# A change to a kernel

A Trainium2 kernel in Tile for eight cores. Each change is traced through the code before it is run; then its result is given, and at the end why.

## The reference

~~~python
import math
import jax
import jax.numpy as jnp
from jax import lax
import numpy as np
D_MODEL = 1024
BATCH = 1
SEQ = 512
DEPTH = 1
MEM_LEN = 256
POOL_WIDTH = D_MODEL // 2
POOL_WINDOWS = (2, 4, 8, 16)
POOL_GROUPS = len(POOL_WINDOWS)
POOL_GROUP_WIDTH = POOL_WIDTH // POOL_GROUPS
DIFF_HEADS = 4
DIFF_HEAD_DIM = 64
DIFF_V_DIM = 2 * DIFF_HEAD_DIM
Q_WIDTH = DIFF_HEADS * 2 * DIFF_HEAD_DIM
ATTN_WIDTH = DIFF_HEADS * DIFF_V_DIM
MIX_WIDTH = POOL_WIDTH + ATTN_WIDTH
IN_PROJ_WIDTH = POOL_WIDTH + 2 * Q_WIDTH + ATTN_WIDTH + MIX_WIDTH
Q_BLOCK = 128
ROPE_THETA = 10000.0
CROSS_HEADS = 4
CROSS_HEAD_DIM = D_MODEL // CROSS_HEADS
D_FF = 4 * D_MODEL
NORM_EPS = 1e-6
NEG_BIG = -1e30
kernel_name = "hybrid_pool_diffattn_gated_block"
def rms_norm(x, g):
    xf = x.astype(jnp.float32)
    y = xf * lax.rsqrt(jnp.mean(xf * xf, axis=-1, keepdims=True) + NORM_EPS)
    return (y * g.astype(jnp.float32)).astype(x.dtype)
def lambda_init_fn(layer_idx):
    return 0.8 - 0.6 * math.exp(-0.3 * layer_idx)
def apply_rope(t):
    S = t.shape[1]
    dh = t.shape[-1]
    inv_freq = ROPE_THETA ** (-jnp.arange(0, dh, 2, dtype=jnp.float32) / dh)
    ang = jnp.arange(S, dtype=jnp.float32)[:, None] * inv_freq[None, :]
    cos = jnp.cos(ang)[None, :, None, None, :].astype(t.dtype)
    sin = jnp.sin(ang)[None, :, None, None, :].astype(t.dtype)
    t1, t2 = jnp.split(t, 2, axis=-1)
    return jnp.concatenate([t1 * cos - t2 * sin, t2 * cos + t1 * sin], axis=-1)
def causal_multiscale_pool(u, w_pool, pool_scale):
    B, S, _ = u.shape
    ug = u.reshape(B, S, POOL_GROUPS, POOL_GROUP_WIDTH)
    pos = jnp.arange(S)
    outs = []
    for g, w in enumerate(POOL_WINDOWS):
        xg = ug[:, :, g].astype(jnp.float32)
        c = jnp.cumsum(xg, axis=1)
        lag = jnp.pad(c, ((0, 0), (w, 0), (0, 0)))[:, :S]
        cnt = jnp.minimum(pos + 1, w).astype(jnp.float32)[None, :, None]
        outs.append((c - lag) / cnt - xg)
    z = jnp.stack(outs, axis=2).astype(u.dtype)
    y = jnp.einsum('bsgc,gcd->bsgd', z, w_pool).reshape(B, S, POOL_WIDTH)
    return y * pool_scale
def diff_attention(q, k, v, lam):
    B, S, H, _, Dh = q.shape
    E = v.shape[-1]
    nb = S // Q_BLOCK
    scale = Dh ** -0.5
    qb = q.reshape(B, nb, Q_BLOCK, H, 2, Dh).transpose(1, 0, 2, 3, 4, 5)
    kpos = jnp.arange(S)
    def one_block(args):
        q_blk, i = args
        qpos = i * Q_BLOCK + jnp.arange(Q_BLOCK)
        s = jnp.einsum('bqhcd,bkhcd->bhcqk', q_blk, k,
                       preferred_element_type=jnp.float32) * scale
        mask = kpos[None, :] <= qpos[:, None]
        p = jax.nn.softmax(jnp.where(mask, s, NEG_BIG), axis=-1)
        a = p[:, :, 0] - lam * p[:, :, 1]
        return jnp.einsum('bhqk,bkhe->bqhe', a.astype(v.dtype), v)
    o = lax.map(one_block, (qb, jnp.arange(nb)))
    return o.transpose(1, 0, 2, 3, 4).reshape(B, S, H, E)
def memory_cross_attention(h, mem_n, w_cq, w_ckv, w_co):
    B, S, _ = h.shape
    M = mem_n.shape[1]
    q = (h @ w_cq).reshape(B, S, CROSS_HEADS, CROSS_HEAD_DIM)
    kv = (mem_n @ w_ckv).reshape(B, M, 2, CROSS_HEADS, CROSS_HEAD_DIM)
    k, v = kv[:, :, 0], kv[:, :, 1]
    s = jnp.einsum('bshd,bmhd->bhsm', q, k,
                   preferred_element_type=jnp.float32) * CROSS_HEAD_DIM ** -0.5
    p = jax.nn.softmax(s, axis=-1).astype(v.dtype)
    o = jnp.einsum('bhsm,bmhd->bshd', p, v).reshape(B, S, D_MODEL)
    return o @ w_co
def setup_float32(seed: int = 0) -> dict:
    key = jax.random.key(0)
    ks = jax.random.split(key, 24)
    f32 = jnp.float32
    def nrm(k, shape, scale):
        return jax.random.normal(k, shape, f32) * scale
    def gain(k, shape):
        return 1.0 + 0.02 * jax.random.normal(k, shape, f32)
    L = DEPTH
    return {
        "x": jax.random.normal(ks[0], (BATCH, SEQ, D_MODEL), f32),
        "mem": jax.random.normal(ks[1], (BATCH, MEM_LEN, D_MODEL), f32),
        "g_mix": gain(ks[2], (L, D_MODEL)),
        "w_in": nrm(ks[3], (L, D_MODEL, IN_PROJ_WIDTH), D_MODEL ** -0.5),
        "w_pool": nrm(ks[4], (L, POOL_GROUPS, POOL_GROUP_WIDTH, POOL_GROUP_WIDTH), POOL_GROUP_WIDTH ** -0.5),
        "pool_scale": gain(ks[5], (L, POOL_WIDTH)),
        "lambda_q1": nrm(ks[6], (L, DIFF_HEAD_DIM), 0.1),
        "lambda_k1": nrm(ks[7], (L, DIFF_HEAD_DIM), 0.1),
        "lambda_q2": nrm(ks[8], (L, DIFF_HEAD_DIM), 0.1),
        "lambda_k2": nrm(ks[9], (L, DIFF_HEAD_DIM), 0.1),
        "g_subln": gain(ks[10], (L, DIFF_V_DIM)),
        "w_out": nrm(ks[11], (L, MIX_WIDTH, D_MODEL), MIX_WIDTH ** -0.5),
        "g_cross": gain(ks[12], (L, D_MODEL)),
        "g_mem": gain(ks[13], (L, D_MODEL)),
        "w_cq": nrm(ks[14], (L, D_MODEL, D_MODEL), D_MODEL ** -0.5),
        "w_ckv": nrm(ks[15], (L, D_MODEL, 2 * D_MODEL), D_MODEL ** -0.5),
        "w_co": nrm(ks[16], (L, D_MODEL, D_MODEL), D_MODEL ** -0.5),
        "g_mlp": gain(ks[17], (L, D_MODEL)),
        "w_up": nrm(ks[18], (L, D_MODEL, D_FF), D_MODEL ** -0.5),
        "w_down": nrm(ks[19], (L, D_FF, D_MODEL), D_FF ** -0.5),
        "g_final": gain(ks[20], (D_MODEL,)),
    }
def reference_float32(x, mem, g_mix, w_in, w_pool, pool_scale, lambda_q1, lambda_k1,
              lambda_q2, lambda_k2, g_subln, w_out, g_cross, g_mem, w_cq, w_ckv,
              w_co, g_mlp, w_up, w_down, g_final):
    B, S, _ = x.shape
    splits = [POOL_WIDTH, POOL_WIDTH + Q_WIDTH, POOL_WIDTH + 2 * Q_WIDTH,
              POOL_WIDTH + 2 * Q_WIDTH + ATTN_WIDTH]
    for l in range(DEPTH):
        lam_init = lambda_init_fn(l)
        h = rms_norm(x, g_mix[l])
        proj = h @ w_in[l]
        u, q, k, v, gate_logits = jnp.split(proj, splits, axis=-1)
        y_pool = causal_multiscale_pool(u, w_pool[l], pool_scale[l])
        q = apply_rope(q.reshape(B, S, DIFF_HEADS, 2, DIFF_HEAD_DIM))
        k = apply_rope(k.reshape(B, S, DIFF_HEADS, 2, DIFF_HEAD_DIM))
        v = v.reshape(B, S, DIFF_HEADS, DIFF_V_DIM)
        lam = (jnp.exp(jnp.sum(lambda_q1[l].astype(jnp.float32) * lambda_k1[l].astype(jnp.float32)))
               - jnp.exp(jnp.sum(lambda_q2[l].astype(jnp.float32) * lambda_k2[l].astype(jnp.float32)))
               + lam_init)
        o = diff_attention(q, k, v, lam)
        o = rms_norm(o, g_subln[l]) * (1.0 - lam_init)
        y_attn = o.reshape(B, S, ATTN_WIDTH)
        gates = jax.nn.sigmoid(gate_logits.astype(jnp.float32)).astype(x.dtype)
        mixed = jnp.concatenate([y_pool, y_attn], axis=-1) * gates
        x = x + mixed @ w_out[l]
        hc = rms_norm(x, g_cross[l])
        mem_n = rms_norm(mem, g_mem[l])
        x = x + memory_cross_attention(hc, mem_n, w_cq[l], w_ckv[l], w_co[l])
        hm = rms_norm(x, g_mlp[l])
        x = x + jnp.square(jax.nn.relu(hm @ w_up[l])) @ w_down[l]
    return rms_norm(x, g_final)
_drawn_inputs = setup_float32
def setup_float32(seed=0):
    import zlib
    import numpy as np
    out = dict(_drawn_inputs(seed))
    spreads = {}
    factors = {'g_mix': 4.334,
     'pool_scale': 8.0,
     'lambda_q1': 6.903,
     'lambda_k2': 8.0,
     'g_subln': 24.222,
     'g_cross': 8.0,
     'g_mem': 8.0,
     'g_mlp': 12.853,
     'g_final': 8.795}
    for name, (base, spread) in spreads.items():
        noise = np.random.default_rng([zlib.crc32(name.encode()), seed]).standard_normal(out[name].shape)
        drawn = base * np.exp(spread * noise) if base else spread * noise
        out[name] = jnp.asarray(drawn.astype(out[name].dtype))
    for name, factor in factors.items():
        out[name] = (out[name] * factor).astype(out[name].dtype)
    return out
def setup_inputs():
    return {k: jnp.asarray(v).astype(jnp.bfloat16) for k, v in setup_float32(0).items()}
def reference(**inputs):
    out = reference_float32(**{k: v.astype(jnp.float32) for k, v in inputs.items()})
    return jax.tree.map(lambda v: v.astype(jnp.bfloat16), out)
~~~

## The kernel

This version passes the check below. Parts that the changes do not touch are left out, as marked.

~~~python
import numpy as np
import ml_dtypes
import concourse.bass as bass
from concourse import mybir
from concourse.libnrt import PhysicalAddress, get_dma_mask_from_physical, logical_to_physical_core_id
from concourse.kernels.custom_comms.operand import DstId, remote_transfer
BF = mybir.dt.bfloat16
F32 = mybir.dt.float32
F32R = mybir.dt.float32r
F16 = mybir.dt.float16
ACTF = mybir.ActivationFunctionType
ALU = mybir.AluOpType
AX = mybir.AxisListType
POOL_WINDOWS = (2, 4, 8, 16)
ARMS = 256
NEG = -1e30
def input_shard_spec():
    return {
        "mem": (None, "core_a", None),
        "w_out": (None, None, None),
        "w_up": (None, None, ("core_b", "hbm")),
        "w_down": (None, ("core_b", "hbm"), None),
    }
def _order(r):
    return [r, 3 - r, 1 - r, 2 + r]
def _tables():
# ... lines 27 to 49 left out
        def blk(tb, sb):
            t = tb * 128 + i[:, None]
            s = sb * 128 + i[None, :]
            cnt = np.minimum(s + 1, w)
            m = np.where((t <= s) & (t > s - w), 1.0 / cnt, 0.0)
            return m - (t == s)
# ... lines 56 to 64 left out
def _mask_engines(src, dst, taken, n):
    free = get_dma_mask_from_physical(src, dst) & ~taken
    es = [e for e in range(16) if free >> e & 1][:n]
    assert len(es) == n
    return sum(1 << e for e in es)
def _peers(arm):
    rank = arm.logical % 8
    base = arm.logical - rank
    phys = [logical_to_physical_core_id(base + k, arm.node_id_4 & 1, trn_type="TRN2") for k in range(8)]
    assert phys[rank] == arm.pa.phys
    return rank, phys
def _xfer(phys_src, phys_dst, engines, sem, src, dst):
    pa = PhysicalAddress.from_phys(phys_dst)
    return remote_transfer(
        dst_ids=[DstId(rid=pa.rid, pnc=pa.pnc)],
        dma_engine_mask=engines,
        remote_sem=sem.sem,
        src=src,
        dst=dst,
    )
def kernel(tc, ins, outs):
# ... lines 86 to 94 left out
    EPS = 1e-6
    groups = [list(range(8))]
    pool_eng = [mybir.EngineType.Pool]
    import contextlib
    with contextlib.ExitStack() as st:
        sb = st.enter_context(tc.tile_pool(name="sb", bufs=1))
        wk_pool = st.enter_context(tc.tile_pool(name="wk", bufs=2))
        ps = st.enter_context(tc.tile_pool(name="ps", bufs=1, space=bass.MemoryType.PSUM))
        def big(name):
            return ps.tile([128, 512], F32, name=name, tag="big", bufs=4)
        def tpt(name, shape, dt=BF):
            return ps.tile(shape, dt, name=name, tag="tp", bufs=2)
        def mark():
            return len(nc.cur_bb.bb.instructions)
        def in_order(lo, engines):
            last = {}
            for i in nc.cur_bb.bb.instructions[lo:]:
                if i.engine not in engines:
                    continue
                if i.engine in last:
                    tc.add_manual_dep(i, last[i.engine].name, mybir.DependencyInfo(
                        mybir.DependencyClass.NoSync, mybir.DependencyReason.DATA), reason="program order")
                last[i.engine] = i
        lo1 = mark()
        wz = sb.tile([128, 512], BF, name="wz")
        nc.vector.memset(wz[:], 1.0)
        pk1 = sb.tile([128, 256], BF, name="pk1")
        ident, perm = pk1[:, 0:128], pk1[:, 128:256]
        gr0 = sb.tile([8, 128], BF, name="gr0")
        xab = [sb.tile([128, 2, 1024], BF, name=f"xab{a}", tag=f"xt{a}") for a in range(2)]
        xoff, head = {}, {}
        def xload(b, eng=nc.sync):
            eng.dma_start(out=xab[b // 2][:, b % 2, :], in_=x_d[0, 128 * b:128 * b + 128, :])
        def offsets(eng):
            ep = eng.partition_id()
            head[eng] = ep % 4
            er = ep // 4
            xoff[eng] = [er, 1 - er, 1 - er, er]
        xload(0)
        xload(1)
        xload(2)
        pid = nc.sync.partition_id()
        offsets(nc.vector)
        nc.scalar.dma_start(out=pk1[:], in_=pk1_d[:, :])
        nc.scalar.dma_start(out=gr0[:], in_=ins["g_mix"].rearrange("o (c p) -> (o c) p", p=128))
        nc.scalar.preload_act_table_set("natural_log_exp_and_others")
        offsets(nc.scalar)
        def warm(n, after=None):
            dm = tpt("dm", [128, 512], F32)
            with (tc.issue_after(after) if after is not None else contextlib.nullcontext()):
                for _ in range(n):
                    nc.tensor.matmul(dm[:], wz[:, 0:128], wz[:], start=True, stop=True)
        warm(6)
        gr = sb.tile([24, 128], BF, name="gr")
        sr = sb.tile([2, 128], BF, name="sr")
        h = pid % 4
        r = pid // 4
        wbf = sb.tile([128, 4, 8, 128], BF, name="wbf", tag="wbf")
        def win_slice(t, col):
            nc.sync.dma_start(out=t, in_=win_d[:, bass.ds(h * 128 + col, 128)].rearrange("(c p) f -> p c f", p=128))
        win_slice(wbf[:, 0], 1024)
        xload(3)
        win_slice(wbf[:, 1], 512)
        rope = sb.tile([128, 1024], F16, name="rope", tag="rope")
        nc.sync.dma_start(out=rope[:], in_=rope_d[bass.ds(pid, 1), :, :].rearrange("o p f -> (o p) f"))
        maskt = sb.tile([128, 384], BF, name="maskt")
        nc.sync.dma_start(out=maskt[:], in_=mask_d[bass.ds(pid, 1), :, :].rearrange("o p f -> (o p) f"))
        lamv = sb.tile([128, 4, 64], BF, name="lamv")
        for k, nm in enumerate(("lambda_q1", "lambda_k1", "lambda_q2", "lambda_k2")):
            nc.sync.dma_start(out=lamv[:, k, :], in_=ins[nm][:, :].to_broadcast([128, 64]))
        def gain(k, nm):
            nc.sync.dma_start(out=gr[8 * k:8 * k + 8, :], in_=ins[nm].rearrange("o (c p) -> (o c) p", p=128))
        wv = sb.tile([128, 8, 128], BF, name="wvv")
        win_slice(wv[:], 1536)
        nc.sync.dma_start(out=sr[0:1, :], in_=ins["pool_scale"][:, bass.ds(h * 128, 128)])
        nc.sync.dma_start(out=sr[1:2, :], in_=ins["g_subln"][:, :])
        wu = sb.tile([128, 8, 128], BF, name="wuu")
        win_slice(wu[:], 0)
        gain(0, "g_mem")
        memt = sb.tile([128, 1024], BF, name="memt")
        nc.sync.dma_start(out=memt[:], in_=mem_d[0])
        gain(1, "g_cross")
        win_slice(wbf[:, 2], 2560)
        gain(2, "g_mlp")
        win_slice(wbf[:, 3], 2048)
        band16 = sb.tile([128, 304], F16, name="band16")
        nc.sync.dma_start(out=band16[:], in_=band_d[bass.ds(pid, 1), :, :].rearrange("o p f -> (o p) f"))
        wpool = sb.tile([128, 128], BF, name="wpool")
        nc.sync.dma_start(out=wpool[:], in_=ins["w_pool"][0, bass.ds(h, 1), :, :].rearrange("o p f -> (o p) f"))
        wo = sb.tile([128, 2, 1024], BF, name="wo")
        for k in range(2):
            nc.sync.dma_start(out=wo[:, k, :], in_=ins["w_out"][0, bass.ds(h * 128 + 512 * k, 128), :])
        wckv = sb.tile([128, 8, 512], BF, name="wckv", tag="wbf")
        for k in range(2):
            nc.sync.dma_start(out=wckv[:, :, 256 * k:256 * k + 256],
                              in_=ins["w_ckv"][0, :, bass.ds(h * 256 + 1024 * k, 256)].rearrange("(c p) f -> p c f", p=128))
        hl, hb, hr = pid % 2, (pid // 2) % 2, pid // 6
        xo = sb.tile([64, 1024], BF, name="xo")
        nc.sync.dma_start(out=xo[:], in_=x_d[0, bass.ds(nc.s_assert_within(hl * 64 + (r + hb * 3 - hr * 2) * 128, 0, 448, skip_runtime_bounds_check_because="the block index of eight core ids is 0, 3, 1 or 2"), 64), :])
        wcq = sb.tile([128, 8, 1024], BF, name="wcq")
        wco = sb.tile([128, 8, 1024], BF, name="wco")
        wup = sb.tile([128, 8, 1024], BF, name="wup")
        gfin = sb.tile([128, 256], BF, name="gfin")
        bulk = lambda t, src, ks, n=2: [nc.sync.dma_start(out=t[:, k:k + n, :], in_=src.rearrange("(c p) f -> p c f", p=128)[:, k:k + n, :]) for k in ks]
        bulk(wcq, ins["w_cq"][0], (0, 2, 4, 6))
        bulk(wco, ins["w_co"][0], (0,), 1)
        kvall = sb.tile([128, 8, 512], BF, name="kvall")
        r1 = sb.tile([96, 4, 512], BF, name="r1")
        h2 = sb.tile([128, 4, 8, 64], BF, name="h2")
        r3 = sb.tile([128, 2, 3, 256], BF, name="r3")
        finb = sb.tile([128, 2, 2, 1024], BF, name="fin")
        nc.gpsimd.memset(finb[:], 0.0)
        cc = st.enter_context(tc.collective(
            replica_groups=groups, shared_outs=[kvall[:], r1[:], h2[:], r3[:], finb[:]], sems=15))
        s_kv, s_r1, s_h2 = cc.sems[:3]
        s_e3 = [cc.sems[3 + 2 * h:5 + 2 * h] for h in range(2)]
        s_fin = [cc.sems[7 + 4 * h:11 + 4 * h] for h in range(2)]
        pkr = sb.tile([128, 256], F32R, name="pkr")
        ident_r, perm_r = pkr[:, 0:128], pkr[:, 128:256]
        def cast(eng, dst, w):
            (nc.scalar.copy if eng == "a" else nc.vector.tensor_copy if eng == "v" else nc.gpsimd.tensor_copy)(dst, w)
            return dst
        ones_r = sb.tile([128, 128], F32R, name="ones_r")
        nc.vector.tensor_copy(ones_r[:], wz[:, 0:128])
        ones_b = sb.tile([128, 1], BF, name="ones_b")
        nc.vector.memset(ones_b[:], 1.0)
        gT0 = sb.tile([128, 8], F32, name="gT0")
        gT = sb.tile([128, 24], F32, name="gT")
        gps = tpt("gps", [128, 8])
        nc.tensor.transpose(gps[:], gr0[:], ident[0:8, 0:8])
        nc.vector.tensor_copy(gT0[:], gps[:])
        scl2 = sb.tile([128, 2], F32, name="scl2")
        def gcol(k, n):
            t = gT0[:] if k == 0 else gT[:, 8 * k - 8:8 * k]
            return t.unsqueeze(2).to_broadcast([128, 8, n])
        eps_t = sb.tile([128, 1], F32, name="eps_t")
        nc.vector.memset(eps_t[:], EPS)
        def rsqrt(dst, v, scale):
            ln = wk_pool.tile([128, 4], F32, name="ln")
            n = dst.shape[1]
            nc.scalar.activation(ln[:, 0:n], v, ACTF.Ln, bias=eps_t[:], scale=scale)
            nc.scalar.activation(dst, ln[:, 0:n], ACTF.Exp, scale=-0.5)
        ss = sb.tile([128, 4], F32, name="ss")
        rs32 = sb.tile([128, 4], F32, name="rs32")
        rsr = sb.tile([128, 4], F32R, name="rsr")
        rs4 = sb.tile([128, 4], F32, name="rs4")
        xT = sb.tile([128, 2, 8, 2, 128], F32R, name="xT", tag="xT")
        xtp = [ps.tile([128, 8, 128], BF, name=f"xtp{p}", tag="big", bufs=4) for p in range(4)]
        def xcol(eng, b, lo, hi):
            return xT[:, b // 2, lo:hi, bass.ds(xoff[eng][b], 1), :].rearrange("p c o k -> p c (o k)")
        def square(b):
            junk = sb.tile([128, 1024], BF, name="junk", tag="junk")
            nc.scalar.activation(junk[:], xab[b // 2][:, b % 2, :], ACTF.Square,
                                 accum_out=ss[:, bass.ds(2 * xoff[nc.scalar][b] + b // 2, 1)])
        wkq = sb.tile([128, 2, 8, 128], F32R, name="wkq", tag="wkq")
        wk, wq = wkq[:, 0], wkq[:, 1]
        for b in range(4):
            xta = ps.tile([128, 3, 128], BF, name=f"xta{b}", tag=f"res{b % 2}")
            for c in range(8):
                t = xta[:, c, :] if c < 3 else xtp[b][:, c, :]
                nc.tensor.transpose(t, xab[b // 2][:, b % 2, c * 128:c * 128 + 128], ident)
            if b == 0:
                square(0)
# ... lines 258 to 267 left out
        cast("p", wq, wbf[:, 1])
        kps = [big(f"kps{j}") for j in range(2)]
        kCS = sb.tile([128, 2, 2, 256], F32R, name="kCS", tag="kCS")
        qps = big("qps")
        kr = big("kr")
        def halves(t):
            return t.rearrange("p (a b k) -> p a b k", a=2, b=2)
        def krope(j):
            for cs in range(2):
                nc.vector.tensor_tensor(kCS[:, j, cs, :].rearrange("p (a k) -> p a k", a=2),
                                        kps[j][:, 0:256].rearrange("p (a k) -> p a k", a=2),
                                        halves(rope[:, 512 * cs:512 * cs + 512])[:, :, j, :], op=ALU.mult)
# ... lines 280 to 291 left out
        rbc = sb.tile([128, 512], F32, name="rbc")
        nc.scalar.copy(rbc[:], rb_ps[:])
        for j in range(2):
            for cs in range(2):
                nc.tensor.matmul(halves(kr[:])[:, :, j, :], (ident_r, perm_r)[cs], kCS[:, j, cs, :],
                                 start=(j == 0 and cs == 0), stop=(cs == 1), skip_group_check=True)
        qC = sb.tile([128, 256], F32R, name="qC", tag="qC")
        qS = sb.tile([128, 256], F32R, name="qS", tag="qS")
        nc.vector.tensor_tensor(qC[:], qps[:, 0:256], rope[:, 0:256], op=ALU.mult)
        nc.vector.tensor_tensor(qS[:], qps[:, 0:256], rope[:, 512:768], op=ALU.mult)
        qr = big("qr")
        nc.tensor.matmul(qr[:, 0:256], ident_r, qC[:], start=True, stop=False)
        nc.tensor.matmul(qr[:, 0:256], perm_r, qS[:], start=False, stop=True)
        scB = [big(f"scB{c}") for c in range(2)]
        for c in range(2):
            vB = scB[c][:].rearrange("p (a b k) -> p a b k", a=2, b=2)[:, :, 1, :]
            nc.tensor.matmul(vB, ident, bass_view_mask(maskt, 0, 2), start=True, stop=False, skip_group_check=True)
        kT = sb.tile([128, 512], F32R, name="kT")
        nc.vector.tensor_tensor(kT[:], kr[:], rbc[:], op=ALU.mult)
        nc.vector.tensor_scalar(rs4[:], rs32[:], 0.125, None, op0=ALU.mult)
        qT = sb.tile([128, 256], F32R, name="qT")
        nc.scalar.copy(qT[:], qr[:, 0:256])
        lj = sb.tile([128, 2, 64], F32, name="lj")
        nc.vector.tensor_tensor(lj[:], lamv[:].rearrange("p (a b) d -> p a b d", b=2)[:, :, 0, :],
                                lamv[:].rearrange("p (a b) d -> p a b d", b=2)[:, :, 1, :], op=ALU.mult)
        ls = sb.tile([128, 2], F32, name="ls")
        nc.vector.tensor_reduce(ls[:], lj[:], axis=AX.X, op=ALU.add)
        le = sb.tile([128, 2], F32, name="le")
        nc.scalar.activation(le[:], ls[:], ACTF.Exp)
        mx = sb.tile([128, 4], F32, name="mx")
        nb = sb.tile([128, 4], F32, name="nb")
        sm = sb.tile([128, 4], F32, name="sm")
        pA = [sb.tile([128, 256], BF, name=f"pA{c}") for c in range(2)]
        pB = [sb.tile([128, 512], BF, name=f"pB{c}") for c in range(2)]
# ... lines 326 to 335 left out
        lam = sb.tile([128, 1], F32, name="lam")
        nlam = sb.tile([128, 1], F32, name="nlam")
# ... lines 338 to 346 left out
        wuv = sb.tile([128, 8, 256], F32R, name="wuv")
        cast("p", wuv[:, :, 128:256], wv[:])
        cast("p", wuv[:, :, 0:128], wu[:])
        wg = [sb.tile([128, 8, 128], F32R, name=f"wg{s}", tag=f"wg{s}") for s in range(2)]
        for s in range(2):
            cast("p", wg[s][:], wbf[:, 2 + s])
        uv = sb.tile([128, 4, 256], F32R, name="uv")
        uvb = [ps.tile([128, 512], F32, name="uvb0", tag="res1"), big("uvb1")]
        gb = ps.tile([128, 512], F32, name="gb", tag="res0")
        gt = sb.tile([128, 512], F32, name="gt")
        rec = sb.tile([128, 4], F32, name="rec")
        cf = sb.tile([128, 2], F32, name="cf")
        aT = sb.tile([128, 6, 128], F32R, name="aT")
        def uvmm(p):
            b, q = uvb[p // 2], p % 2
            for c in range(8):
                nc.tensor.matmul(b[:, 256 * q:256 * q + 256], xT[:, p % 2, c, p // 2, :], wuv[:, c, :],
                                 start=(c == 0 and q == 0), stop=(c == 7), skip_group_check=True)
        def uvev(p):
            nc.scalar.mul(uv[:, p, :], uvb[p // 2][:, 256 * (p % 2):256 * (p % 2) + 256], rs32[:, p:p + 1])
        def gate(s):
            for c in range(8):
                nc.tensor.matmul(gb[:, 256 * s:256 * s + 256], wg[s][:, c, :], xT[:, :, c, 0, :], start=(c == 0 and s == 0),
                                 stop=(c == 7), skip_group_check=True)
        def gate1(s):
            g = gt[:, 256 * s:256 * s + 256]
            nc.vector.scalar_tensor_tensor(g, gb[:, 256 * s:256 * s + 256], -1.0, rbc[:, 0:256], op0=ALU.mult, op1=ALU.mult)
        att = [None, None]
        def weigh(s):
            pp, n = ((pA, 256), (pB, 512))[s]
            a = sb.tile([128, n], BF, name=f"a{s}", tag="aB" if s else "aA")
            dg = sb.tile([128, 128], BF, name=f"dg{s}")
            nc.vector.reciprocal(rec[:, 2 * s:2 * s + 2], sm[:, 2 * s:2 * s + 2])
            nc.vector.tensor_scalar(cf[:, s:s + 1], rec[:, 2 * s + 1:2 * s + 2], sm[:, 2 * s:2 * s + 1], nlam[:],
                                    op0=ALU.mult, op1=ALU.mult)
            nc.vector.scalar_tensor_tensor(a[:], pp[1][:], cf[:, s:s + 1], pp[0][:], op0=ALU.mult, op1=ALU.add)
            nc.vector.tensor_scalar(dg[:], ident, rec[:, 2 * s:2 * s + 1], None, op0=ALU.mult)
            att[s] = (a, dg)
        def turn(s):
            a, dg = att[s]
            n = a.shape[1]
            at = tpt(f"at{s}", [128, n], F32)
            for k in range(n // 128):
                nc.tensor.matmul(at[:, 128 * k:128 * k + 128], a[:, 128 * k:128 * k + 128], dg[:], start=(k == 0),
                                 stop=True, skip_group_check=True)
            (nc.scalar.copy if s else nc.vector.tensor_copy)(
                aT[:, 2 * s:2 * s + n // 128, :].rearrange("p a q -> p (a q)"), at[:])
# ... lines 394 to 422 left out
        wpool_r = sb.tile([128, 128], F32R, name="wpool_r")
        cast("p", wpool_r[:], wpool[:])
        band = sb.tile([128, 304], F32R, name="band")
        cast("p", band[:], band16[:])
        wor = [sb.tile([128, 1024], F32R, name=f"wor{k}", tag=f"xt{k}") for k in range(2)]
# ... lines 428 to 432 left out
        memT = sb.tile([128, 8, 128], F32R, name="memT", tag="memT")
        nc.vector.tensor_tensor(memT[:], mtp[:], gcol(1, 128), op=ALU.mult)
        mixT = sb.tile([128, 2, 256], F32R, name="mixT")
# ... lines 436 to 440 left out
        osq = sb.tile([128, 256], F32R, name="osq", tag="osq")
# ... lines 442 to 444 left out
        for k, (p, lo, n, at) in enumerate(((0, 0, 128, 0), (1, 128, 128, 128), (2, 256, 16, 0), (0, 272, 16, 128), (3, 288, 16, 128))):
            nc.tensor.matmul(zb[:, at:at + n], uv[:, p, 0:128], band[:, lo:lo + n], start=(k == 0), stop=(k > 1), skip_group_check=True)
        zT = sb.tile([128, 256], F32R, name="zT", tag="zT")
        wck = sb.tile([128, 8, 256], F32R, name="wck", tag="wkq")
        cast("p", wck[:], wckv[:, :, 0:256])
        memTb = sb.tile([128, 8, 128], BF, name="memTb")
        cast("p", memTb[:], memT[:])
        kvb = ps.tile([128, 512], F32, name="kvb", tag="res1")
        def kpart(d, lo=0, hi=8):
            for c in range(lo, hi):
                nc.tensor.matmul(kvb[:, 128 * d:128 * d + 128], wck[:, c, 128 * d:128 * d + 128], memT[:, c, :],
                                 start=(c == 0 and d == 0), stop=(c == 7), skip_group_check=True)
# ... lines 457 to 462 left out
        om = sb.tile([128, 256], F32, name="om", tag="om")
        nc.vector.scalar_tensor_tensor(om[:], ob[:, 0:256], scl2[:, 1:2], gaT, op0=ALU.mult, op1=ALU.mult)
        ors = sb.tile([128, 256], F32, name="ors")
# ... lines 466 to 469 left out
        mss = sb.tile([128, 1], F32, name="mss")
        mj = sb.tile([128, 1024], BF, name="mj", tag="junk")
        nc.scalar.activation(mj[:], memt[:], ACTF.Square, accum_out=mss[:])
        mrs = sb.tile([128, 1], F32, name="mrs")
        mrr = sb.tile([128, 1], F32R, name="mrr")
        rsqrt(mrs[:], mss[:], 1.0 / 1024)
        nc.scalar.copy(mrr[:], mrs[:])
        snd1 = sb.tile([128, 4, 8, 64], BF, name="snd1", tag="rope")
# ... lines 478 to 488 left out
        mbc = sb.tile([128, 128], F32, name="mbc")
# ... lines 490 to 494 left out
        own = sb.tile([128, 8, 64], BF, name="own", tag="om")
        nc.vector.tensor_copy(own[:], snd1[:, bass.ds(head[nc.vector], 1), :, :].rearrange("p o c n -> p (o c) n"))
        tri = sb.tile([128, 32], BF, name="tri")
        nc.vector.tensor_tensor(tri[:], ident[:, 0:32], ident[:, 32:64], op=ALU.add)
        nc.vector.tensor_tensor(tri[:], tri[:], ident[:, 64:96], op=ALU.add)
        kvo = sb.tile([128, 512], BF, name="kvo")
# ... lines 501 to 503 left out
        res = [ps.tile([128, 4, 64], F32, name=f"res{k}", tag=f"res{k}") for k in range(2)]
# ... lines 505 to 512 left out
        for arm in tc.SwitchCoreId(pool_eng, n=ARMS):
# ... lines 514 to 525 left out
            cc.remote_dma_broadcast_einops(kvall[:], kvo[:], remote_sem=s_kv, repeat="R p f -> S p R f")
        cc.wait_inc(s_kv, 16, acquire=[kvall[:]])
        cc.wait_inc(s_r1, 12, acquire=[r1[:]])
        def row_stat(tag):
            sq = sb.tile([128, 8, 64], BF, name="sq", tag="junk")
            for k in range(2):
                nc.scalar.activation(sq[:, 4 * k:4 * k + 4, :], res[k][:], ACTF.Square)
            sp = tpt("sp" + tag, [128, 1], F32)
            for c in range(8):
                for q in range(2):
                    nc.tensor.matmul(sp[64 * q:64 * q + 64, :], sq[:, c, :], ones_b[:], start=(c == 0), stop=(c == 7),
                                     skip_group_check=True)
            return sp
        def behind(dmas, t):
            for d in dmas:
                tc.add_manual_dep(d.ins, t.ins.name, mybir.DependencyInfo(mybir.DependencyClass.Sync, mybir.DependencyReason.DATA),
                                  reason="weights queue behind the exchange")
        behind(bulk(wco, ins["w_co"][0], (1,), 1), t1)
        behind(bulk(wco, ins["w_co"][0], (2, 4, 6)), t2)
        up_piece = lambda q: nc.sync.dma_start(out=wup[:, :, 256 * q:256 * q + 256],
                                               in_=ins["w_up"][0].rearrange("(c p) f -> p c f", p=128)[:, :, 256 * q:256 * q + 256])
        behind([up_piece(q) for q in range(2)], t2)
        wdn = sb.tile([128, 8, 1024], BF, name="wdn", tag="xT")
        lo2 = mark()
        x1g = sb.tile([128, 8, 64], BF, name="x1g", tag="qC")
        for k in range(2):
            for a in range(4):
                nc.tensor.matmul(res[k][32 * a:32 * a + 32].rearrange("p c n -> p (c n)"), tri[0:96, :],
                                 r1[:, a, 256 * k:256 * k + 256], start=False, stop=True, skip_group_check=True,
                                 tile_position=(0, 32 * a))
            nc.vector.tensor_tensor(x1g[:, 4 * k:4 * k + 4, :], res[k][:], gcol(2, 64)[:, 4 * k:4 * k + 4, :], op=ALU.mult)
        qcp = [big(f"qcp{i}") for i in range(2)]
        qcT = sb.tile([128, 8, 64], BF, name="qcT", tag="qS")
        def qpart(k):
            for dc in range(8):
                nc.tensor.matmul(qcp[dc // 4][:, dc % 4 * 64:dc % 4 * 64 + 64], wcq[:, k, dc * 128:dc * 128 + 128], x1g[:, k, :],
                                 start=(dc % 4 == 0 and k == 0), stop=(k == 7), skip_group_check=True)
        for k in range(8):
            qpart(k)
        sp1 = row_stat("1")
        cr2 = sb.tile([128, 1], F32, name="cr2")
        crr = sb.tile([128, 1], F32, name="crr")
        nc.vector.tensor_copy(qcT[:, 0:4, :].rearrange("p c n -> p (c n)"), qcp[0][:, 0:256])
        nc.scalar.copy(qcT[:, 4:8, :].rearrange("p c n -> p (c n)"), qcp[1][:, 0:256])
        rsqrt(crr[:], sp1[:], 1.0 / 1024)
        nc.vector.tensor_scalar(cr2[:], crr[:], 1.0 / 16, None, op0=ALU.mult)
        csp = [big(f"csp{i}") for i in range(2)]
        for pr in range(2):
            for c in range(2):
                for hf in range(2):
                    hd = 2 * pr + hf
                    kv_k = kvall[:].rearrange("p (a q) f -> p a q f", a=2)[:, :, hd, 128 * c:128 * c + 128]
                    nc.tensor.matmul(csp[pr][64 * hf:64 * hf + 64, 0:256], qcT[:, 2 * hd + c, :], kv_k,
                                     start=(c == 0), stop=(c == 1), skip_group_check=True)
        warm(6)
        cmx = sb.tile([128, 2], F32, name="cmx")
        cnb = sb.tile([128, 2], F32, name="cnb")
        csm = sb.tile([128, 2], F32, name="csm")
        cp = sb.tile([128, 2, 256], BF, name="cp")
        crec = sb.tile([128, 2], F32, name="crec")
        dgc = sb.tile([128, 2, 128], BF, name="dgc")
        cpT = sb.tile([128, 4, 128], BF, name="cpT", tag="aB")
# ... lines 588 to 593 left out
        for pr in range(2):
            nc.vector.reciprocal(crec[:, pr:pr + 1], csm[:, pr:pr + 1])
            nc.vector.tensor_scalar(dgc[:, pr, :], ident, crec[:, pr:pr + 1], None, op0=ALU.mult)
            for mh in range(2):
                nc.tensor.matmul(ctp[pr][:, 128 * mh:128 * mh + 128], cp[:, pr, 128 * mh:128 * mh + 128], dgc[:, pr, :],
                                 start=(mh == 0), stop=True, skip_group_check=True)
        for pr in range(2):
            eng = nc.vector.tensor_copy if pr == 0 else nc.scalar.copy
            eng(cpT[:, 2 * pr:2 * pr + 2, :].rearrange("p a q -> p (a q)"), ctp[pr][:])
        ocp = [big(f"ocp{i}") for i in range(2)]
        ocT = sb.tile([128, 8, 64], BF, name="ocT")
        for hd in range(4):
            pr, hf = hd // 2, hd % 2
            for d in range(2):
                ch = 2 * hd + d
                for mh in range(2):
                    nc.tensor.matmul(ocp[pr][:, 64 * (ch % 4):64 * (ch % 4) + 64], kvall[:, hd + 4 * mh, 256 + 128 * d:384 + 128 * d],
                                     cpT[:, 2 * pr + mh, 64 * hf:64 * hf + 64],
                                     start=(hf == 0 and d == 0 and mh == 0), stop=(mh == 1), skip_group_check=True)
            if hf == 1:
                eng = nc.vector.tensor_copy if pr == 0 else nc.scalar.copy
                eng(ocT[:, 4 * pr:4 * pr + 4, :].rearrange("p c n -> p (c n)"), ocp[pr][:, 0:256])
        for hf in range(2):
            for k in range(8):
                for dc in range(4 * hf, 4 * hf + 4):
                    nc.tensor.matmul(res[hf][:, dc % 4, :], wco[:, k, dc * 128:dc * 128 + 128], ocT[:, k, :],
                                     start=False, stop=(k == 7), skip_group_check=True)
            t3 = nc.vector.tensor_tensor(h2[:, 0, 4 * hf:4 * hf + 4, :], res[hf][:], gcol(3, 64)[:, 4 * hf:4 * hf + 4, :], op=ALU.mult)
        in_order(lo2, (mybir.EngineType.PE, mybir.EngineType.Activation, mybir.EngineType.DVE))
        for arm in tc.SwitchCoreId(pool_eng, n=ARMS):
            rank, phys = _peers(arm)
            g, me = rank // 4 * 4, rank % 4
            for hf in range(2):
                tr, taken = [], 0
                for k in range(1, 4):
                    d = (me + k) % 4
                    m = _mask_engines(phys[rank], phys[g + d], taken, 4)
                    taken |= m
                    tr.append(_xfer(phys[rank], phys[g + d], m, s_h2,
                                    h2[:, 0, 4 * hf:4 * hf + 4, :].rearrange("p c n -> p (c n)"),
                                    h2[:, 4 - k, 4 * hf:4 * hf + 4, :].rearrange("p c n -> p (c n)")))
                cc.remote_dma_fused(tr)
        behind([up_piece(q) for q in (2, 3)], t3)
        behind(bulk(wdn, ins["w_down"][0], (0, 2, 4, 6)), t3)
        gf_d = ins["g_final"]
        for q in range(4):
            behind([nc.sync.dma_start(out=gfin[32 * q:32 * q + 32, :],
                                      in_=gf_d[256 * q:256 * q + 256].unsqueeze(0).to_broadcast([32, 256]))], t3)
        actT = sb.tile([128, 8, 256], BF, name="actT", tag="rope")
        def act(ps, dst, n):
            rl = wk_pool.tile([128, 8 * 64], BF, name="rl")
            nc.scalar.activation(rl[:, 0:n], ps, ACTF.Relu)
            v = rl[:, 0:n].rearrange("p (a n) -> p a n", a=dst.shape[1])
            nc.vector.tensor_tensor(dst, v, v, op=ALU.mult)
        ubo = big("ubo")
        for fc in range(4):
            for k in range(8):
                nc.tensor.matmul(ubo[:, 64 * fc:64 * fc + 64], wup[:, k, fc * 128:fc * 128 + 128], h2[:, 0, k, :],
                                 start=(fc == 0 and k == 0), stop=(k == 7), skip_group_check=True)
        act(ubo[:, 0:256], actT[:, 0:4, 0:64], 256)
        sp2 = row_stat("2")
        sps2 = sb.tile([64, 1], F32, name="sps2")
        nc.vector.tensor_copy(sps2[:], sp2[0:64, :])
        sel = sb.tile([64, 2, 4, 32], F32, name="sel")
        for h in range(2):
            nc.vector.tensor_copy(sel[:, h], ident[0:64, 0:64].rearrange("p (r t) -> p t r", t=2)[:, h, :].unsqueeze(1).to_broadcast([64, 4, 32]))
        quad1 = sb.tile([128, 32], F32, name="quad1")
        quad2 = sb.tile([128, 32], F32, name="quad2")
        nc.vector.tensor_tensor(quad1[:], ident[:, 0:32], ident[:, 32:64], op=ALU.add)
        nc.vector.tensor_tensor(quad2[:], ident[:, 64:96], ident[:, 96:128], op=ALU.add)
        quad = sb.tile([128, 4, 32], F32R, name="quad")
        nc.vector.tensor_tensor(quad[:], quad1[:].unsqueeze(1).to_broadcast([128, 4, 32]),
                                quad2[:].unsqueeze(1).to_broadcast([128, 4, 32]), op=ALU.add)
        x2b = sb.tile([128, 8, 64], BF, name="x2b", tag="zT")
        for k in range(2):
            nc.scalar.copy(x2b[:, 4 * k:4 * k + 4, :], res[k][:])
        xrp = big("xrp")
        for q in range(4):
            for h in range(2):
                for c in range(2):
                    nc.tensor.matmul(xrp[32 * q:32 * q + 32, 256 * h + 128 * c:256 * h + 128 * c + 128],
                                     x2b[:, 2 * q + c, :].rearrange("p (r t) -> p t r", t=2)[:, h, :], ident, start=(h == 0 and c == 0), stop=True,
                                     skip_group_check=True, tile_position=(0, 32 * q))
        spq = tpt("spq", [128, 2], F32)
        for h in range(2):
            nc.tensor.matmul(spq[:, h:h + 1], sel[:, h].rearrange("p q r -> p (q r)"), sps2[:], start=(h == 0), stop=True,
                             skip_group_check=True)
        warm(2)
        v2 = sb.tile([128, 2], F32, name="v2")
        r2 = sb.tile([128, 2], F32, name="r2")
        r2s = sb.tile([128, 2], F32, name="r2s")
        nc.vector.tensor_scalar(v2[:], spq[:], 1.0 / 1024, EPS, op0=ALU.mult, op1=ALU.add)
        nc.vector.reciprocal(r2[:], v2[:])
        nc.vector.scalar_tensor_tensor(r2s[:], r2[:], 1.0 / 1024, r2[:], op0=ALU.mult, op1=ALU.mult)
        x2v = sb.tile([128, 2, 256], BF, name="x2v", tag="osq")
        for h in range(2):
            nc.scalar.mul(x2v[:, h, :], xrp[:, 256 * h:256 * h + 256], v2[:, h:h + 1])
        cc.wait_inc(s_h2, 24, acquire=[h2[:, 1:4]])
        for f2 in range(4):
            ub = big(f"ub{f2}")
            s0, n = (0, 256) if f2 > 1 else (1, 192)
            for q in range(2):
                fc = 2 * f2 + q
                for k in range(8):
                    nc.tensor.matmul(ub[:, n * q:n * q + n], wup[:, k, fc * 128:fc * 128 + 128], h2[:, s0:4, k, :],
                                     start=(q == 0 and k == 0), stop=(k == 7), skip_group_check=True)
            act(ub[:, 0:2 * n], actT[:, 2 * f2:2 * f2 + 2, 64 * s0:256], 2 * n)
        gr2 = sb.tile([128, 2, 256], F32, name="gr2", tag="wg0")
        for h in range(2):
            nc.vector.tensor_scalar(gr2[:, h, :], gfin[:], r2[:, h:h + 1], None, op0=ALU.mult)
        snd3 = sb.tile([128, 2, 3, 256], BF, name="snd3", tag="kCS")
        rsum = sb.tile([128, 2, 256], F32R, name="rsum", tag="memT")
        def down(db, h, n, lo, hi, first, last):
            for fc in range(lo, hi):
                for q in range(4):
                    nc.tensor.matmul(db[32 * q:32 * q + 32, 0:256], actT[:, fc, 64 * n:64 * n + 64].rearrange("p (r t) -> p t r", t=2)[:, h, :],
                                     wdn[:, fc, 256 * q:256 * q + 256], start=(first and fc == 0), stop=(last and fc == 7),
                                     skip_group_check=True, tile_position=(0, 32 * q))
        for h in range(2):
            for n in (1, 2, 3):
                db = big(f"db{h}{n}")
                down(db, h, n, 0, 8, True, True)
                (nc.vector.tensor_copy if (h + n) % 2 else nc.scalar.copy)(snd3[:, h, n - 1, :], db[:, 0:256])
        for arm in tc.SwitchCoreId(pool_eng, n=ARMS):
            rank, phys = _peers(arm)
            g, me = rank // 4 * 4, rank % 4
            for h in range(2):
                for n in (1, 2, 3):
                    d = (me + n) % 4
                    cc.remote_dma_fused([_xfer(phys[rank], phys[g + d], _mask_engines(phys[rank], phys[g + d], 0, 16),
                                               s_e3[h][n // 3], snd3[:, h, n - 1, :], r3[:, h, 3 - n, :])])
        fo = sb.tile([128, 2, 256], BF, name="fo", tag="om")
        fg = sb.tile([128, 2, 256], BF, name="fg", tag="wg1")
        fj = sb.tile([128, 2, 256], BF, name="fj", tag="junk")
        fss = sb.tile([128, 2], F32R, name="fss")
        frs = sb.tile([128, 2], F32, name="frs")
        own_db = [ps.tile([128, 256], F32, name=f"own_db{h}", tag=f"res{h}") for h in range(2)]
        fsp = [tpt(f"fsp{h}", [128, 1], F32) for h in range(2)]
        def first_parts(h):
            cc.wait_inc(s_e3[h][0], 32, acquire=[r3[:, h, 1:3, :]])
            nc.vector.tensor_tensor(rsum[:, h, :], r3[:, h, 2, :], r3[:, h, 1, :], op=ALU.add)
        def add_parts(h):
            nc.tensor.matmul(own_db[h][:], ident_r, rsum[:, h, :], start=False, stop=False, skip_group_check=True)
            cc.wait_inc(s_e3[h][1], 16, acquire=[r3[:, h, 0, :]])
            nc.tensor.matmul(own_db[h][:], ident, r3[:, h, 0, :], start=False, stop=True, skip_group_check=True)
        def squares(h):
            with nc.allow_low_precision(reason="float32r sums feed a float32r matmul"):
                nc.scalar.activation(fj[:, h, :], own_db[h][:], ACTF.Square, accum_out=fss[:, h:h + 1])
            nc.vector.tensor_tensor(fg[:, h, :], own_db[h][:], gr2[:, h, :], op=ALU.mult)
        def row_sum(h):
            nc.tensor.matmul(fsp[h][:], quad[:].rearrange("p a b -> p (a b)"), fss[:, h:h + 1], start=True, stop=True)
        def rows(h):
            rsqrt(frs[:, h:h + 1], fsp[h][:], r2s[:, h:h + 1])
            nc.vector.tensor_scalar(fo[:, h, :], fg[:, h, :], frs[:, h:h + 1], None, op0=ALU.mult)
        for h in range(2):
            nc.tensor.matmul(own_db[h][:], ident, x2v[:, h, :], start=True, stop=False, skip_group_check=True)
        down(own_db[0], 0, 0, 0, 8, False, False)
        first_parts(0)
        add_parts(0)
        squares(0)
        down(own_db[1], 1, 0, 0, 6, False, False)
        row_sum(0)
        first_parts(1)
        down(own_db[1], 1, 0, 6, 8, False, False)
        rows(0)
        add_parts(1)
        squares(1)
        row_sum(1)
        rows(1)
        for arm in tc.SwitchCoreId(pool_eng, n=ARMS):
            rank, phys = _peers(arm)
            rr, j = rank // 4, rank % 4
            for h in range(2):
                tr, taken = [], 0
                for q in range(4):
                    m = _mask_engines(phys[rank], phys[0], taken, 2 if rr else 4)
                    taken |= m
                    tr.append(_xfer(phys[rank], phys[0], m, s_fin[h][rank // 2], fo[32 * q:32 * q + 32, h, :],
                                    finb[32 * j:32 * j + 32, h, rr, 256 * q:256 * q + 256]))
                cc.remote_dma_fused(tr)
        for h in range(2):
            for p in (0, 1, 2, 3):
                rr, j = p // 2, p % 2 * 2
                got = finb[32 * j:32 * j + 64, h, rr, :]
                for arm in tc.SwitchCoreId(pool_eng, n=ARMS):
                    if arm.logical % 8 == 0:
                        cc.wait_inc(s_fin[h][p], (32, 32, 16, 16)[p], acquire=[got])
                r0 = 128 * _order(rr)[j // 2]
                (nc.sync, nc.scalar)[p % 2].dma_start(
                    out=out[0, r0:r0 + 128, :].rearrange("(r t) c -> t r c", t=2)[h], in_=got)
def bass_view_mask(maskt, a, b):
    return maskt[:].rearrange("p (a k) -> p a k", a=3)[:, a:b + 1:b - a, :]
~~~

## The check

Each version is built for the chip and then run in the instruction-level simulator with its race detector on. The run must end, and the outputs must be finite and agree with the reference within bounds. A version can fail by a data race, a semaphore race, a deadlock, NaN or inf, wrong values, a read of memory that it has not written, or a refusal by the build. The simulator fills memory that was never written with NaN and refuses most reads of bytes that still belong to an earlier tile. Tile gives a tile its slot at its first write; tiles of one tag take their slots in the order in which the code first writes them, while other ready work may be reordered; a deadlock over slots is found when the kernel is built.

## Change 1, to the kernel above

~~~diff
--- before.py
+++ after.py
@@ -706,7 +706,7 @@
         def down(db, h, n, lo, hi, first, last):
             for fc in range(lo, hi):
                 for q in range(4):
-                    nc.tensor.matmul(db[32 * q:32 * q + 32, 0:256], actT[:, fc, 64 * n:64 * n + 64].rearrange("p (r t) -> p t r", t=2)[:, h, :],
+                    nc.tensor.matmul(db[32 * q:32 * q + 32, 0:256], actT[:, fc, 64 * n + 32 * h:64 * n + 32 * h + 32],
                                      wdn[:, fc, 256 * q:256 * q + 256], start=(first and fc == 0), stop=(last and fc == 7),
                                      skip_group_check=True, tile_position=(0, 32 * q))
         for h in range(2):
~~~

### Trace

1. The diff has one hunk, in `down`. The stationary operand of every down-projection matmul changes from `actT[:, fc, 64n:64n+64].rearrange("p (r t) -> p t r", t=2)[:, h, :]` to `actT[:, fc, 64 * n + 32 * h:64 * n + 32 * h + 32]`. The buffer touched is `actT` [128, 8, 256] BF, tag "rope". The destinations `db` and `own_db`, the moving operand `wdn`, the start/stop flags, `tile_position`, semaphores and tags stay as they were.

2. Legality and shape. The old operand is 128 partitions by 32 columns at step 2, and the new one is 128 by 32 at step 1. The output is `db[32q:32q+32, 0:256]`, so 32 stationary columns still give 32 output rows. The start offset 64n+32h in bf16 is a multiple of 64 bytes, which meets element alignment. The SBUF operand takes its partitions from dim 0. Nothing here gives the build cause to refuse.

3. Bounds and written bytes. First trip: h=0, n=1, columns 64..95. Middle: h=0, n=3, columns 192..223. Last of the sending loop: h=1, n=3, columns 224..255, inside 256. For `own_db`, n=0 gives columns 0..31 and 32..63.
   - `act(ubo[:, 0:256], actT[:, 0:4, 0:64], 256)` writes fc 0..3, columns 0..63.
   - f2=0,1 write fc 0..3, columns 64..255.
   - f2=2,3 write fc 4..7, columns 0..255.
   Every column is written under this name before `down` reads it, so no unwritten read arises.

4. Ordering. Is any dependency lost because the footprint changed? The two halves h=0 and h=1 together still cover the same 64 columns of each n, and Tile tracks accesses to `actT` by its actual slices. The receive waits `s_e3[h][0]` 32 and `s_e3[h][1]` 16 see the same transfers of `snd3[:, h, n - 1, :]`. No count changes, so neither a race nor a hang comes from this line.

5. Which token does each output row now carry? The old row r of quadrant q in half h held token 2r+h of the block. The new row r holds token 32h+r. For h=0: r=0 gives 0 against 0, r=1 gives 1 against 2, r=16 gives 16 against 32, r=31 gives 31 against 62. For h=1: r=0 gives 32 against 1, r=31 gives 63 against 63. Only tokens 0 and 63 coincide.

6. Does the residual follow the new order? `xrp` is formed from `x2b[:, 2 * q + c, :].rearrange("p (r t) -> p t r", t=2)[:, h, :]`, which is token 2r+h. It goes through `x2v[:, h, :]` into `own_db[h]` with `start=True`, and `down(own_db[0], 0, 0, 0, 8, False, False)` accumulates on it. Row r of `own_db[0]` therefore sums the residual of token 2r and the MLP of token r. At r=1 that is token 2 plus token 1's MLP. The suspicion holds.

7. Do the row scales follow? `sel` is built from `ident[0:64, 0:64].rearrange("p (r t) -> p t r", t=2)[:, h, :]`, so `spq`, `v2`, `r2`, `r2s` and `gr2` belong to token 2r+h. They too stay interleaved.

8. Does the output store undo a contiguous order? The final DMA writes `out[...].rearrange("(r t) c -> t r c", t=2)[h]` from `finb[32j:32j+64, h, rr, :]`. With two cores of 32 rows each, row r of a core's half h lands at token 64·core + 2r + h. The store is interleaved, so the MLP of token 32h+r lands on output token 2r+h.

9. Can the partner partials repair this? All eight cores run the same `down`, so the `snd3` parts received in `r3[:, h, ...]` carry the same order 32h+r. The partial sums agree with one another but disagree with the residual, the scales and the store.

10. Size of the error. The reference multiplies `g_mlp` by 12.853 and squares the relu, with `w_up` and `w_down` scaled by fan-in. The unit-scale estimate is an MLP term on the order of 12.853² ≈ 165, so it is a large part of `x` ahead of the final norm. Placing another token's MLP on 62 of every 64 rows changes the output grossly. All values remain finite, since each is a true MLP row with positive normalisers.

11. Weighing. Legality, bounds, coverage and synchronisation all closed. The one fault, token order in `down` against `xrp`, `sel` and the interleaved store, holds on every schedule. The forecast is a run that ends with finite but wrong outputs.

Verdict before the run: it gives wrong values (chance of passing: 2 in 100).

### Result

The version gave wrong values.

~~~text
AssertionError: relative error 1.265709e+00 > 2e-2
assert 1.265708818306411 < 0.02
~~~

## Trying a fix

Steps 5 to 8 found this fault; the relative error 1.265709e+00 against 2e-2 is its finite misplacement of MLP rows. A repair that keeps the contiguous slice, `xrp`, `sel` and the store must supply columns 32h+r holding token 2r+h. Writing `h2[:, 0]` deinterleaved does that once, upstream of sends and both up-projections, while `down` stays contiguous.

~~~diff
--- before.py
+++ after.py
@@ -619,5 +619,8 @@
                     nc.tensor.matmul(res[hf][:, dc % 4, :], wco[:, k, dc * 128:dc * 128 + 128], ocT[:, k, :],
                                      start=False, stop=(k == 7), skip_group_check=True)
-            t3 = nc.vector.tensor_tensor(h2[:, 0, 4 * hf:4 * hf + 4, :], res[hf][:], gcol(3, 64)[:, 4 * hf:4 * hf + 4, :], op=ALU.mult)
+            for par in range(2):
+                t3 = nc.vector.tensor_tensor(h2[:, 0, 4 * hf:4 * hf + 4, 32 * par:32 * par + 32],
+                                             res[hf][:].rearrange("p c (r t) -> p t c r", t=2)[:, par],
+                                             gcol(3, 32)[:, 4 * hf:4 * hf + 4, :], op=ALU.mult)
         in_order(lo2, (mybir.EngineType.PE, mybir.EngineType.Activation, mybir.EngineType.DVE))
         for arm in tc.SwitchCoreId(pool_eng, n=ARMS):
~~~

Every core sends its 64 columns in the order 2r+h, and matmul columns keep that order through `ubo`, `ub` and `actT`, so the contiguous slice in `down` meets `xrp`, `sel` and the store. `h2` has no other reader. Both writes together cover the old bytes, and the sends depend on both. No tile, tag or semaphore count changes. The small risk is the strided PSUM view, which keeps two free dimensions. Chance of passing: 95 in 100.

The patched version was refused by the build.

~~~text
(Matmult: I-3903)Source Kernel "test_kernel:timed_kernel"File "kernel.py",line 747 [INTERNAL_ERROR] [NCC_IXCG864] ISA check failed - Please open a support ticket at https:/issues/new. You may also be able to obtain more information using the 'XLA_IR_DEBUG' and 'XLA_HLO_DEBUG' environment variables.
~~~

### A second try, on top of the first

The run does not show the first cause wrong: no wrong value is reported, only a refusal by the build. The ISA check rejects Matmult I-3903 at line 747. The first patch added three lines, so counting from the hunk at 706 puts that line in `row_sum`: `nc.tensor.matmul(fsp[h][:], quad[:]..., fss[:, h:h + 1], start=True, stop=True)`. Its operands are float32r and it streams one column; the other printed float32r matmuls stream 16 or more. That odd width is the likely objection; the message names no rule. Neither the change nor the first patch edits this line, so what exposed it remains unshown. A repair can use a one-column form that the build accepts. `spq` has it: F32 `sel` against F32 `sps2`. Making `quad` and `fss` F32 copies that form and keeps the sum.

~~~diff
--- before.py
+++ after.py
@@ -665,5 +665,5 @@
         nc.vector.tensor_tensor(quad1[:], ident[:, 0:32], ident[:, 32:64], op=ALU.add)
         nc.vector.tensor_tensor(quad2[:], ident[:, 64:96], ident[:, 96:128], op=ALU.add)
-        quad = sb.tile([128, 4, 32], F32R, name="quad")
+        quad = sb.tile([128, 4, 32], F32, name="quad")
         nc.vector.tensor_tensor(quad[:], quad1[:].unsqueeze(1).to_broadcast([128, 4, 32]),
                                 quad2[:].unsqueeze(1).to_broadcast([128, 4, 32]), op=ALU.add)
@@ -729,5 +729,5 @@
         fg = sb.tile([128, 2, 256], BF, name="fg", tag="wg1")
         fj = sb.tile([128, 2, 256], BF, name="fj", tag="junk")
-        fss = sb.tile([128, 2], F32R, name="fss")
+        fss = sb.tile([128, 2], F32, name="fss")
         frs = sb.tile([128, 2], F32, name="frs")
         own_db = [ps.tile([128, 256], F32, name=f"own_db{h}", tag=f"res{h}") for h in range(2)]
~~~

Both operands of the refused matmul become F32, as in the one-column `spq` matmul, so a float32r restriction no longer applies. Tile sizes, tags, counts and PSUM use stay equal, and the square sums keep at least their former precision. The deinterleaved `h2` remains and should give right values. The risk is that the ISA check objects to something other than the dtype with one column, or that a further matmul is refused next. Chance of passing: 77 in 100.

The patched version passed the check.

The run confirms both patches together; the patched version was not run on a chip. They cure the token order and keep the contiguous slice in `down`, for two `h2` writes per half instead of one and F32 instead of float32r in the row sum. Whether the one-column width was the objection stays untested. Permuting the `actT` write would be another place.

## Why change 1 failed

The rule comes from the code: all terms accumulated into one row, with its scales and its store, must belong to one token. Before the change, the interleaved `rearrange` in `down` protected this, since `h2` and `actT` held tokens in natural order. The first patch moves the same permutation to the `h2` writes on all cores, so column 32h+r holds token 2r+h and every block of `actT` inherits it. `xrp`, `sel` and the store need no edit: `x2b` and `sps2` come from `res`, which keeps the natural order, `sel` picks tokens 2r+h out of `sps2`, and the store reads the finished rows.

The build's refusal concerns `row_sum`, not token order. The runs bear out only that the build refused this matmul with float32r operands and one streamed column, and accepted it with F32 operands. The kernel passed with the same line, so what exposed it is not shown, and no general rule for float32r follows.

On a chip, the contiguous slice over naturally ordered `actT` would give wrong values as well, since the addresses themselves select the wrong columns; no chip run is shown.

The trace in hindsight. The forecast for the change was right. Steps 5 and 6 decided it, and both hold; steps 7 and 8 hold against `sel` and the store. Recounted, the two orders agree only at h=0, r=0 and at h=1, r=31, so 62 of 64 rows are wrong. The estimate 12.853² ≈ 165 in step 10 is a rough size, and the printed error settles that the effect is gross. No step rested on left-out lines. The trace did not examine the dtype and width of the `row_sum` matmul, which surfaced only as a refusal after the first patch; the patched version passes with F32 there.

To carry over. When a matmul's stationary slice changes from a strided to a contiguous token selection, list which token each output row then holds and compare it with every other term accumulated into that row, its scales and the final store.
